# A change to a kernel

A Trainium2 kernel in raw Bass. Each change is traced through the code before it is run; then its result is given, and at the end why.

## The inputs

From the reference program:

~~~python
D_MODEL = 1024
BATCH = 1
SEQ = 256
DEPTH = 2
N_MEM = 256
D_MIX = D_MODEL
CONV_HEADS = 4
CONV_DIM = D_MIX // 4
CONV_WIDTH = 3
REC_HEADS = 4
REC_DIM = D_MIX // 2
REC_HEAD_DIM = REC_DIM // REC_HEADS
REC_EXPAND = 128
REC_FDIM = REC_HEADS * REC_EXPAND
CHUNK = 64
POOL_DIM = D_MIX - CONV_DIM - REC_DIM
POOL_WINDOWS = (2, 4, 8, 16)
POOL_GROUP = POOL_DIM // len(POOL_WINDOWS)
D_IN = 3 * CONV_DIM + 2 * REC_FDIM + 2 * REC_DIM + POOL_DIM
CA_HEADS = 4
CA_HEAD_DIM = D_MODEL // CA_HEADS
D_FF = 2816
ALPHA = (2.0 * DEPTH) ** 0.25
BETA = (8.0 * DEPTH) ** -0.25
LN_EPS = 1e-5
RMS_EPS = 1e-6
DEPTH_2 = 1
PLE_DIM = 256
LRU_WIDTH = D_MODEL
LRU_BLOCKS = 8
LRU_BLOCK = LRU_WIDTH // LRU_BLOCKS
CONV_WIDTH_2 = 4
LRU_C = 8.0
LRU_A_MIN = 0.9
LRU_A_MAX = 0.999
GLA_HEADS = 4
GLA_DK = D_MODEL // 2 // GLA_HEADS
GLA_DV = D_MODEL // GLA_HEADS
GLA_RANK = 16
GLA_TAU = 16.0
GLA_CHUNK = 64
N_EXPERTS = 32
TOP_K = 4
D_FF_2 = D_MODEL
SWIGLU_LIMIT = 7.0
SWIGLU_ALPHA = 1.702
def setup_inputs(seed=0):
    out = dict(first_inputs(seed))
    for name, value in second_inputs(seed + 1).items():
        if name != "x":
            out[name + "_2"] = value
    return out
def setup_inputs(seed=0):
    import zlib
    import numpy as np
    out = dict(_drawn_inputs(seed))
    spreads = {}
    factors = {'rec_norm_g': 4.74,
     'pool_scale': 3.691,
     'ln2_g_2': 8.66,
     'ln2_b_2': 8.146,
     'w_ple_gate_2': 23.656,
     'b_ple_gate_2': 200.0,
     'p_2': 5.97,
     'w_ple_2': 5.932}
    for name, (base, spread) in spreads.items():
        noise = np.random.default_rng([zlib.crc32(name.encode()), seed]).standard_normal(out[name].shape)
        drawn = base * np.exp(spread * noise) if base else spread * noise
        out[name] = __import__('jax').numpy.asarray(drawn.astype(out[name].dtype))
    for name, factor in factors.items():
        out[name] = (out[name] * factor).astype(out[name].dtype)
    return out
~~~

## The kernel

This version passes the check below. Parts that the changes do not touch are left out, as marked.

~~~python
from contextlib import ExitStack, contextmanager
import numpy as np
import concourse.bass as bass
from concourse import mybir
F32 = mybir.dt.float32
F32R = mybir.dt.float32r
U8 = mybir.dt.uint8
ALU = mybir.AluOpType
ACT = mybir.ActivationFunctionType
AX = mybir.AxisListType
P = 128
T = 256
TT = T // P
D = 1024
DT = D // P
LAYERS = 2
FF = 2816
CH = 256
NCH = FF // CH
RING = 12
SLOT = 2048
ALPHA = (2.0 * LAYERS) ** 0.25
ALPHA2 = 2.0 ** 0.25
LN_EPS = 1e-5
# ... lines 25 to 37 left out
Q, K, PR, SU, FQ, FK, AA, AX_, V, Y = 0, 1024, 2048, 3072, 4096, 5120, 6144, 7168, 7680, 9728
# ... lines 39 to 41 left out
WORK = 20804
# ... lines 43 to 47 left out
SPARE = RING + len(EXTRA)
# ... lines 49 to 66 left out
    def __init__(self, book, sem, key, unit=1):
        self.book, self.sem, self.key, self.unit = book, sem, key, unit
        self.n, self.loops = 0, []
    def add(self, name):
        self.n += 1
        assert (self.key, name) not in self.book.place, (self.key, name)
        self.book.place[self.key, name] = (self.n, tuple(self.loops))
        return self.sem
    def at(self, name, plus=0, **iters):
        if self.book.old_place is None:
            return 1
        n, loops = self.book.old_place[self.key, name]
        v = plus + n
        for loop in loops:
            per = self.book.old_per[self.key, loop]
            it = iters[loop] if loop in iters else self.book.iters[loop]
            if per and not (isinstance(it, int) and it == 0):
                v = v + it * per
        return v * self.unit
@contextmanager
def counted(book, eng, name, n, lines, also=None):
# ... lines 88 to 135 left out
ORDER_MIX2 = ("xa1", "xa2", "xa3", "q0", "q1", "k0", "k1", "v0", "v1", "v2", "v3", "go0", "go1", "go2", "go3",
              "mb0", "mb1", "mb2", "mb3", "ga0", "ga1", "ga2", "ga3", "ma0", "ma1", "ma2", "ma3")
def ffn_order(tag):
    out = [(tag, "up", 0)] if tag != ("f1", 0) else []
    for c in range(1, 9):
        out += [(tag, "gate", c), (tag, "up", c), (tag, "down", c - 1)]
    out += [(tag, what, c) for c in (9, 10) for what in ("gate", "up")]
# ... lines 143 to 145 left out
    for L in range(LAYERS):
# ... lines 147 to 150 left out
def program(nc, book, a):
    book.iters = {}
    with ExitStack() as ctx:
        def sb(name, shape, dt=F32):
            return ctx.enter_context(nc.sbuf_tensor(name, shape, dt))
        def line(name, unit=1):
            return Line(book, ctx.enter_context(nc.semaphore(name)), name, unit)
        with nc.sbuf_tensor("ring", [P, RING, SLOT], F32) as ring, nc.sbuf_tensor("work", [P, WORK], F32) as work:
# ... lines 159 to 162 left out
        work_halves, at = {}, 0
        for off, size in ((HDH, 1536), (HDL, 1536), (MEMH, 2048)):
            if off > at:
                sb(f"between{off}", [P, off - at])
            work_halves[off] = sb(f"work_halves{off}", [P, size], F32R)
            at = off + size
# ... lines 169 to 171 left out
        hT = sb("hT", [P, DT, T])
        ident = sb("ident", [P, P])
        ones = sb("ones", [P, P])
# ... lines 175 to 187 left out
        epsc = sb("epsc", [P, 3])
# ... lines 189 to 192 left out
        ps = ctx.enter_context(nc.psum_tensor("ps", [P, 8, 512], F32))
        loaded = [line(f"loaded{s}", 16) for s in range(SPARE + 2)]
        used = [line(f"used{s}") for s in range(SPARE + 2)]
        emptied = [line(f"emptied{b}") for b in range(8)]
        pe_full = line("pe_full")
        act_done = line("act_done")
        dve_done = line("dve_done")
        pool_done = line("pool_done")
        hi_done = line("hi_done")
        lo_done = line("lo_done")
        sel_ready = line("sel_ready")
        h_ready = line("h_ready")
        x_in = [line(f"x_in{t}", 16) for t in range(TT)]
        lnp_in = line("lnp_in", 16)
        prm = line("param_loads", 16)
        tables = line("tables", 16)
        ple_in = line("ple_in", 16)
        bias_in = line("bias_in", 16)
        out_done = line("out_done", 16)
        passed = ctx.enter_context(nc.semaphore("passed"))
        slot_of = book.slots
        order = split_order()
        place_of = {name: n for n, name in enumerate(order)}
        half_split = {"xa1"} | {name for L in range(LAYERS) for name in
                                (("rf1", L), ("cq1", L), (("f1", L), "up", 0), (("f2", L), "up", 0))}
        def w(off, size, shape=None, **kw):
            v = work[:, off:off + size]
# ... lines 220 to 231 left out
        x_both = x_halves[:].rearrange("p (k s t) -> p s k t", s=2, k=DT)
        xh, xl = x_both[:, 0, :, :], x_both[:, 1, :, :]
        mh = work_halves[MEMH][:].rearrange("p (k t) -> p k t", k=DT)
        ml = ring_halves[ML][:].rearrange("p (k t) -> p k t", k=DT)
# ... lines 236 to 241 left out
        def second_half(tile, name):
            if name in half_split:
                return tile.rearrange("p (k n) -> p k n", k=DT)[:, :, P:CH]
# ... lines 245 to 248 left out
        def t_bank(tag, t):
            first = 4 + 2 * t if tag[0] == "B" else 2 * t if tag[0] != 1 else 2 - 2 * t
            return first
# ... lines 252 to 275 left out
        def cell(s):
            if s >= SPARE:
                return spare[:, s - SPARE, :]
            return ring[:, s, :] if s < RING else w(EXTRA[s - RING], SLOT)
# ... lines 280 to 288 left out
        def gate_high_free(eng, j):
            for what, n in (("u", DT), ("d", 4)):
                for k in range(n):
                    if slot_of.get(weight(LAST, what, k)) == GATE_HIGH[j]:
                        slot_used(eng, weight(LAST, what, k))
        gut = hT[:].rearrange("p k t -> p (k t)")
        rows_of = gut[:, 1024:1536]
        def slot_used(eng, name, plus=0, **iters):
            s = slot_of[name]
            eng.wait_ge(used[s].sem, used[s].at(name, plus + 1, **iters))
        def plain(eng):
            eng.sem_inc(passed, 1)
        block = ctx.enter_context(nc.Block())
        @block.sync
# ... lines 303 to 311 stand in the diff
                used[s].add(name)
                loaded[s].add(name)
                slot_of[name] = s
                n = 1
                for x in src.shape[1:]:
                    n *= x
                dst = ring[0:part, s, 0:n]
                if shape:
                    dst = dst.rearrange(shape, **kw)
                sp.wait_ge(used[s].sem, used[s].at(name))
                sp.dma_start(dst, src).then_inc(loaded[s].sem, 16)
            def load_pair(name, second, src):
                n = pos[0] % len(CELLS)
                pos[0] += 2
                s, s2 = CELLS[n], CELLS[n + 1]
                loaded[s].add(name)
                for x, i in ((name, s), (second, s2)):
                    used[i].add(x)
                    slot_of[x] = i
                    sp.wait_ge(used[i].sem, used[i].at(x))
                    plain(sp)
                if s < RING:
                    sp.dma_start(ring[:, s:s + 2, :].rearrange("p s n -> p (s n)"), src).then_inc(loaded[s].sem, 16)
# ... lines 335 to 346 left out
                sp.dma_start(dst, src.rearrange("p (s n) -> p s n", s=2)).then_inc(loaded[s].sem, 16)
            def load_spare(name, second, src):
                loaded[SPARE].add(name)
                for x, i in ((name, SPARE), (second, SPARE + 1)):
                    used[i].add(x)
                    slot_of[x] = i
                sp.dma_start(spare[:], src.rearrange("p (s n) -> p s n", s=2)).then_inc(loaded[SPARE].sem, 16)
            def columns(wt, c0):
                return wt.rearrange("(k p) n -> p k n", p=P)[:, :, c0:c0 + CH]
            def rows(wt, k0, n=2):
                return wt.rearrange("(k p) n -> p k n", p=P)[:, k0:k0 + n, :]
# ... lines 358 to 363 left out
            def params():
                sp.dma_start(cnt[:], a["c_cnt"]).then_inc(prm.add("cnt"), 16)
                sp.dma_start(brout[:], a["b_router_2"]).then_inc(prm.add("brout"), 16)
                def row(name, b, at):
                    src = a[name]
                    flat = {1: "a -> a", 2: "a n -> (a n)", 3: "a b n -> (a b n)"}[len(src.shape)]
                    v = src.rearrange(flat).rearrange("(r n) -> r n", n=P)
# ... lines 371 to 377 left out
                for nm, at in COLS_EVEN_ODD.items():
                    sp.dma_start(work[at:at + 4, Y + 384:Y + 640], a[nm].rearrange("a (k n) -> (a k) n", n=CH))\
# ... lines 380 to 388 left out
                            .then_inc(prm.add("all" if (L, g) == (LAYERS - 1, 3) else ("wpool", L, g)), 16)
            lng, lnb = (a[x].rearrange("l j n -> (l j) n") for x in ("ln_g", "ln_b"))
            def ffn(tag, wg, wu, wd):
                L = tag[1]
                g, u = (x.rearrange("l (k p) n -> p l k n", p=P) for x in (wg, wu))
                d = wd.rearrange("l (k p) n -> p l k n", p=P)
                opening = tag == ("f1", 0)
                def gate(c):
                    load((tag, "gate", c), g[:, L, :, c * CH:c * CH + CH], "p (k n) -> p k n", k=DT)
                def up(c):
# ... lines 399 to 405 stand in the diff
                    ln_params((2, L), lng, lnb, L * 4 + 2)
                for c in range(1, 9):
                    gate(c)
                    if (opening, c) == (True, 2):
                        params()
                    up(c)
                    if (opening, c) == (True, 2):
                        load("mem", a["mem"].rearrange("a (t p) n -> p (a t) n", p=P), "p (t n) -> p t n", t=TT)
                    if (opening, c) == (True, 4):
                        load("mask", a["c_mask"].rearrange("p l t -> p (l t)"), None)
                    down(c - 1)
                ln_params((0 if tag[0] == "f1" else 3, L), lng, lnb, L * 4 + (0 if tag[0] == "f1" else 3))
                for c in (9, 10):
                    gate(c)
# ... lines 420 to 422 left out
            for L in range(LAYERS):
# ... lines 424 to 427 left out
                def win_cols(name, c0):
                    load((name, L), win[:, L, :, c0:c0 + CH], "p (k n) -> p k n", k=DT)
                def full_cols(name, nm, c0):
                    load((name, L), wl(nm)[:, L, :, c0:c0 + CH], "p (k n) -> p k n", k=DT)
                def full_rows(name, nm, k0):
                    load((name, L), wl(nm)[:, L, k0:k0 + 2, :], "p (k n) -> p k n", k=2)
# ... lines 434 to 438 left out
                for j in range(4):
                    full_cols(f"ck{j}", "ca_k", CH * j)
# ... lines 441 to 444 left out
                for j, k0 in enumerate((0, 6, 2, 4)):
                    full_rows(f"wo{j}", "w_out", k0)
                sp.wait_ge(pe_full.sem, pe_full.at(("ms", "r", 1, L)))
                ln_params((1, L), lng, lnb, L * 4 + 1)
                for j in range(4):
                    full_cols(f"cq{j}", "ca_q", CH * j)
# ... lines 451 to 454 left out
            def cols2(name, c0):
                load(name, columns(win2, c0), "p (k n) -> p k n", k=DT)
            for j in range(4):
                cols2(f"xa{j}", CH * j)
            load("glr", win2.rearrange("(k p) n -> p k n", p=P)[:, :, 5120:5136], "p (k n) -> p k n", k=DT)
            for j in range(2):
                cols2(f"q{j}", 2048 + CH * j)
            cols2("k0", 2560)
            load("lrur", a["lru_w_r_2"].rearrange("a g c d -> c (a g) d"), "p (g d) -> p g d", g=8)
            cols2("k1", 2560 + CH)
# ... lines 465 to 468 left out
            load("glg", a["gla_w_gate_2"].rearrange("a r n -> (a r) n"), None, part=16)
# ... lines 470 to 473 left out
            for j in range(4):
                cols2(f"go{j}", 4096 + CH * j)
            for j in range(4):
                cols2(f"mb{j}", 6160 + CH * j)
            for j in range(4):
                cols2(f"ga{j}", 1024 + CH * j)
# ... lines 480 to 487 left out
            for j in range(4):
                cols2(f"ma{j}", 5136 + CH * j)
# ... lines 490 to 500 left out
            def bias_loads(dst, name):
                src = a["b_down_2"].rearrange("a e n -> (a e) n")
                for g in range(4):
                    sp.dma_start(dst[32 * g:32 * g + 32], src[:, 512 * (g % 2):512 * (g % 2) + 512])\
                        .then_inc(bias_in.add((name, g) if g < 3 else name), 16)
            def expert_up(i, e):
                for k in range(0, DT, 2):
# ... lines 508 to 514 left out
            pos[0] = 0
# ... lines 516 to 519 left out
            with counted(book, sp, "e", TURNS, loaded + used) as e:
# ... lines 521 to 525 left out
            pos[0], size[0] = GATE_FIRST, RING
            load("bpg", a["b_ple_gate_2"], None, part=1)
# ... lines 528 to 530 left out
            s = pos[0] % RING
            used[s].add("last norm")
            slot_of["last norm"] = s
            sp.wait_ge(used[s].sem, used[s].at("last norm"))
            for i, x in enumerate(("ln2_g_2", "ln2_b_2")):
                sp.dma_start(ring[:, s, i * D:i * D + D], a[x][0:1, :].to_broadcast([P, D]))\
                    .then_inc(loaded[s].add("last norm" if i else "last norm scale"), 16)
# ... lines 538 to 543 left out
        def _(pe):
            for s in range(SPARE + 2):
                pe.sem_inc(used[s].sem, 1)
            for b in range(8):
                pe.sem_inc(emptied[b].sem, 1)
            def open_bank(b, name):
                emptied[b].add(name)
                pe.wait_ge(emptied[b].sem, emptied[b].at(name))
            def evacuated(b, name):
                pe.wait_ge(emptied[b].sem, emptied[b].at(name, 1))
            def arrived(name, plus=0):
                s = slot_of[name]
                pe.wait_ge(loaded[s].sem, loaded[s].at(name, plus))
                return s
            def release(mm, name):
                mm.then_inc(used[slot_of[name]].sem, 1)
            def full(mm, name):
                mm.then_inc(pe_full.add(name), 1)
            def column_strip(name, bank, pt, xhigh=xh, xlow=xl):
                high, low = high_of(name), ring_halves[slot_of[name]]
                for k in range(DT):
                    o = k * CH + pt * P
                    for n, (wt, x) in enumerate(((high, xhigh), (high, xlow), (low, xhigh))):
                        mm = pe.matmul(ps[:, bank, pt * T:pt * T + T], wt[:, o:o + P], x[:, k, :],
                                       start=(k == 0 and n == 0), stop=(k == DT - 1 and n == 2))
                return mm
            def by_columns(name, bank, xhigh=xh, xlow=xl):
                open_bank(bank, name)
                pe.wait_ge(lo_done.sem, lo_done.at(name))
                for pt in range(2):
                    mm = column_strip(name, bank, pt, xhigh, xlow)
                release(mm, name)
            def by_columns_wide(name, banks):
# ... lines 577 to 579 left out
                high, low = high_of(name), ring_halves[slot_of[name]]
                for pt, b in enumerate(banks):
                    for k in range(DT):
                        o = k * CH + pt * P
                        parts = [(high, ps[:, b, :], x_both[:, :, k, :]), (low, ps[:, b, 0:T], xh[:, k, :])]
                        for n, (wt, out, x) in enumerate(parts if k < DT - 1 else parts[::-1]):
                            mm = pe.matmul(out, wt[:, o:o + P], x, start=(k == 0 and n == 0),
                                           stop=(k == DT - 1 and n == 1))
                release(mm, name)
            def rows_part(name, lhs, kk, t, start=False, stop=False, halves_of=(0, 1)):
                high, low = high_of(name), ring_halves[slot_of[name]]
# ... lines 591 to 597 left out
            def by_rows(name, lhs, start=False, stop=False, opening=None, t0_event=None):
                pe.wait_ge(lo_done.sem, lo_done.at(name))
                for t in range(TT):
                    if opening:
                        open_bank(4 + 2 * t, opening)
                        open_bank(5 + 2 * t, opening)
# ... lines 604 to 607 left out
                release(mm, name)
            def halves(k0, xhigh=xh, xlow=xl):
                return lambda kk, t: tuple(x[:, k0 + kk, t * P:t * P + P] for x in (xhigh, xlow))
            def strip(tag, k):
                return bass.ds(CH * (k // 2) + k % 2, P, step=2) if tag[0] == "A" else slice(k * P, k * P + P)
            def transposes(tag, t, src):
                b = t_bank(tag, t)
                open_bank(b, ("T", tag, t))
                open_bank(b + 1, ("T", tag, t))
                for k in range(DT):
                    if tag != ("x",) and k == 0:
                        pe.wait_ge(dve_done.sem, dve_done.at(("hn half", tag, t)))
                    if tag != ("x",) and k == 4:
                        normed(tag, t)
                    mm = pe.transpose(ps[:, b + k // 4, (k % 4) * P:(k % 4) * P + P], src[:, t, strip(tag, k)],
                                      ident[:])
                full(mm, ("T", tag, t))
            def normed(tag, t):
                pe.wait_ge(dve_done.sem, dve_done.at(("hn", tag, t)))
            def turned_copied(tag, t):
                for b in range(2):
                    evacuated(t_bank(tag, t) + b, ("T", tag, t))
            def tail(tag, parts):
# ... lines 631 to 645 left out
                for i, (name, lhs, ready) in enumerate(parts):
                    if i == 2:
                        transposes(tag, 0, hn)
                        release(last_part(name, lhs, 1), name)
# ... lines 650 to 652 left out
                    release(mm, name)
            def first_pair(tag, pair):
                (a_name, a_bank), (b_name, b_bank) = pair
                def half(name, bank, t, pts):
                    for pt in pts:
                        for k in range(DT):
                            o = k * CH + pt * P
                            mm = pe.matmul(ps[:, bank, pt * T + t * P:pt * T + t * P + P],
                                           ring[:, slot_of[name], o:o + P], hT[:, k, t * P:t * P + P],
                                           start=(k == 0), stop=(k == DT - 1))
                    return mm
                turned_copied(tag, 0)
                open_bank(a_bank, a_name)
                arrived(a_name)
# ... lines 667 to 669 left out
                arrived(b_name)
                half(b_name, b_bank, 0, (0,))
                turned_copied(tag, 1)
                release(half(a_name, a_bank, 1, (0, 1)), a_name)
# ... lines 674 to 676 left out
                release(column_strip(b_name, b_bank, 1), b_name)
            def whole_columns(name, bank):
                open_bank(bank, name)
                s = arrived(name)
                for pt in range(2):
                    for k in range(DT):
                        mm = pe.matmul(ps[:, bank, pt * T:pt * T + T],
                                       ring[:, s, k * CH + pt * P:k * CH + pt * P + P], hT[:, k, :],
                                       start=(k == 0), stop=(k == DT - 1))
                release(mm, name)
            def split_inputs(tag):
                pe.wait_ge(dve_done.sem, dve_done.at(("xlow", tag, 1)))
# ... lines 689 to 695 stand in the diff
                if opening:
                    split_inputs(before)
                def gate_up(c):
                    by_columns_wide((tag, "gate", c), (2, 3))
                    by_columns_wide((tag, "up", c), (0, 1))
                def hid(c):
                    def lhs(kk, t):
                        o = kk * T + t * P
                        return hidden_high(c)[:, o:o + P], hidden_low(c)[:, o:o + P]
                    return lhs
                def hid_ready(c):
                    pe.wait_ge(dve_done.sem, dve_done.at(("hidden", tag, c)))
                def turn_memory(t):
                    s = arrived("mem")
# ... lines 710 to 712 left out
                    for k in range(DT):
                        mm = pe.transpose(ps[:, b + k // 4, (k % 4) * P:(k % 4) * P + P],
                                          ring[:, s, t * D + k * P:t * D + k * P + P], ident[:])
                    if t == 0:
                        full(mm, ("T", "mem", 0))
                    else:
                        release(mm, "mem")
                for c in range(1, 9):
                    gate_up(c)
                    if opening and c == 2:
                        turn_memory(0)
                    if opening and c == 5:
# ... lines 725 to 734 left out
                    by_rows((tag, "down", c - 1), hid(c - 1), start=(c == 1), opening=("acc", tag) if c == 1 else None)
                    if opening and c == 2:
# ... lines 737 to 780 left out
            def mix(L):
# ... lines 782 to 796 left out
                for j in range(2):
                    name = (f"ri{j}", L)
                    pe.wait_ge(lo_done.sem, lo_done.at(name))
                    high, low = high_of(name), ring_halves[slot_of[name]]
# ... lines 801 to 810 left out
                    release(mm, name)
# ... lines 812 to 827 left out
                by_rows(("cv0", L), halves(0, mh, ml), start=True, opening=("cv", L))
                for j in range(2):
                    open_bank(j, ("ms", "r", j, L))
                    pe.wait_ge(act_done.sem, act_done.at(("sq", r, j)))
                    mm = pe.matmul(ps[:, j, :], ones[:], work[:, PR + 512 * j:PR + 512 * j + 512], start=True, stop=True)
# ... lines 833 to 838 left out
                by_rows(("wo0", L), halves(0), start=True, opening=("wo", L))
                tail((1, L), [((f"wo{j}", L), halves(k0), lambda k0=k0: y_ready(k0 // 2))
                              for j, k0 in ((1, 6), (2, 2), (3, 4))])
            def cross_attention(L):
# ... lines 843 to 880 left out
                turn(1, 5)
                weighted(0, 4, 6)
                weighted(1, 5, 7)
                scores(3)
                mixed_ready(0, 6)
                by_rows(("co0", L), halves(0), start=True, opening=("co", L))
                turn(2, 2)
                turn(3, 3)
                weighted(2, 2, 0)
# ... lines 890 to 901 stand in the diff
                cross_attention(L)
                ffn(("f2", L), (2, L), (3, L))
            first_pair((3, LAYERS - 1), (("xa0", 0), ("xa1", 1)))
            by_columns("xa2", 2)
            by_columns("xa3", 3)
            open_bank(0, "glr")
            s = arrived("glr")
            for k in range(DT):
                mm = pe.matmul(ps[0:16, 0, 0:T], ring[:, s, k * 16:k * 16 + 16], hT[:, k, :],
                               start=(k == 0), stop=(k == DT - 1))
            release(mm, "glr")
            by_columns("q0", 1)
            by_columns("q1", 2)
            by_columns("k0", 3)
            def lru(which, js, banks):
                s = arrived("lru" + which)
                for j, b in zip(js, banks):
                    open_bank(b, ("lru", which, j))
                    for kk in range(2):
                        g = 2 * j + kk
                        mm = pe.matmul(ps[:, b, kk * T:kk * T + T], ring[:, s, g * P:g * P + P],
# ... lines 923 to 925 left out
                if js[-1] == 3:
                    release(mm, "lru" + which)
# ... lines 928 to 931 left out
            by_rows("v0", halves(0), start=True, opening="v")
            evacuated(0, "glr")
            s = arrived("glg")
            for j in range(2):
                open_bank(2 + j, ("zg", j))
                for kk in range(2):
                    c0 = (2 * j + kk) * P
                    mm = pe.matmul(ps[:, 2 + j, kk * T:kk * T + T], ring[0:16, s, c0:c0 + P], work[0:16, FQ:FQ + T],
# ... lines 940 to 942 left out
            release(mm, "glg")
# ... lines 944 to 952 left out
            evacuated(3, "k0")
# ... lines 954 to 964 left out
            for j in range(2):
                open_bank(6 + j, ("ms", "g", j))
                for hh in range(2):
                    pe.wait_ge(act_done.sem, act_done.at(("sq", "g", 2 * j + hh)))
                    for uu in range(2):
                        u = 2 * (2 * j + hh) + uu
                        mm = pe.matmul(ps[:, 6 + j, hh * T:hh * T + T], ones[:], work[:, PR + u * T:PR + u * T + T],
# ... lines 972 to 977 left out
            def w2o_part(j, kk, t, halves_of=(0, 1)):
                s = slot_of[f"w2o{j}"]
                for half in halves_of:
                    mm = pe.matmul(ps[:, acc_bank(after, t) + half, :], yT[:, 2 * j + kk, t * P:t * P + P],
                                   ring[:, s, kk * D + half * 512:kk * D + half * 512 + 512],
                                   start=(j == 0 and kk == 0), stop=(j == 3 and kk == 1))
                return mm
            def y_part(j):
                arrived(f"w2o{j}")
# ... lines 987 to 994 left out
            release(mm, "w2o0")
# ... lines 996 to 1008 left out
            for j in (1, 2):
                for kk in range(2):
                    mm = w2o_part(j, kk, 1)
                release(mm, f"w2o{j}")
            transposes(after, 0, hn)
            release(w2o_last(1), "w2o3")
            def router(t):
                turned_copied(after, t)
                open_bank(2 * t, ("router", t))
                pe.matmul(ps[:, 2 * t, 0:32], ones[0:1, :], brout[0:1, :], start=True, stop=False)
                for k in range(DT):
                    mm = pe.matmul(ps[:, 2 * t, 0:32], hT[:, k, t * P:t * P + P], w(ROUTER + k * 32, 32),
                                   start=False, stop=(k == DT - 1))
# ... lines 1022 to 1030 left out
            turned_copied(after, 0)
# ... lines 1032 to 1049 left out
            open_bank(0, "pos")
# ... lines 1051 to 1053 left out
            for o, terms in ((64, [(ones[:], chosen[0]), (ones[:], chosen[1])]), (0, [(before, chosen[0])]),
                             (32, [(ones[:], chosen[0]), (before, chosen[1])])):
                for i, (lhs, rhs) in enumerate(terms):
                    mm = pe.matmul(ps[:, 0, o:o + 32], lhs, rhs, start=(i == 0), stop=(i == len(terms) - 1))
            full(mm, "pos")
# ... lines 1059 to 1076 left out
            def whole_rows(name, lhs, is_first, is_last, here=False):
                s = slot_of[name] if here else arrived(name)
# ... lines 1079 to 1084 left out
                mm.then_inc(used[s].sem, 1)
# ... lines 1086 to 1092 left out
            def combine(name):
                for t in range(TT):
                    for half in range(2):
                        lo = half * CAP
                        mm = pe.matmul(ps[:, 4 + 2 * t + half, :], work[lo:lo + CAP, GGT + t * P:GGT + t * P + P],
                                       work[lo:lo + CAP, YS:YS + 512], start=False, stop=False,
                                       skip_group_check=True)
# ... lines 1100 to 1103 left out
            def few():
                def last_biases():
                    evacuated(1, "gT")
                    pe.wait_ge(bias_in.sem, bias_in.at("last"))
                    for t in range(TT):
                        for half in range(2):
                            pe.matmul(ps[:, 4 + 2 * t + half, :], group(work, t, half)[:, GT:GT + P],
                                      group(spare, t, half)[:, 0, 0:512], start=False, stop=False,
                                      skip_group_check=True)
                def gate_up(ph):
                    for x in range(2):
                        open_bank(x, (ph, "gu", x))
                    def gate_up_half(k, x):
                        s = slot_of[weight(ph, "u", k)]
                        for lo, c0 in ((0, 0), (CAP, D)):
                            mm = pe.matmul(ps[lo:lo + CAP, x, :], work[:, XG + k * CAP:XG + k * CAP + CAP],
                                           cell(s)[:, c0 + 512 * x:c0 + 512 * x + 512],
                                           start=(k == 0), stop=(k == DT - 1))
                        return mm
                    for k in range(DT - 2):
                        if (ph, k) == (LAST, 4):
                            combine_last()
                        if k % 2 == 0:
                            arrived(weight(ph, "u", k))
                        for x in range(2):
                            mm = gate_up_half(k, x)
                        release(mm, weight(ph, "u", k))
                    arrived(weight(ph, "u", DT - 2))
                    for x in range(2):
                        for k in (DT - 2, DT - 1):
                            if (ph, x, k) == (LAST, 1, DT - 1):
                                turned(LAST, 0)
                            mm = gate_up_half(k, x)
                            if x:
                                release(mm, weight(ph, "u", k))
                            elif k == DT - 1:
# ... lines 1140 to 1144 left out
                def rows_turned(name, turned_name):
                    evacuated(2, name)
                    open_bank(0, turned_name)
                    for b in range(4):
                        mm = pe.transpose(ps[:, 0, b * P:b * P + P],
                                          rows_of[:, bass.ds(CH * (b // 2) + b % 2, P, step=2)], ident[:])
# ... lines 1151 to 1165 left out
                def down(ph):
                    open_bank(3, (ph, "y"))
                    for j in range(4):
# ... lines 1169 to 1179 left out
                        mm.then_inc(used[s].sem, 1)
# ... lines 1181 to 1211 left out
            def many():
                def gate_up(ph, j):
                    for what, bank, c0 in (("g", 2 * (j % 2), 0), ("u", 2 * (j % 2) + 1, D)):
                        open_bank(bank, (ph, "all", what, j))
                        for pt in range(2):
                            o = c0 + 512 * (j // 2) + 2 * (j % 2) + pt
                            for k in range(DT):
# ... lines 1219 to 1223 left out
                                if (j, what, pt) == (3, "u", 1):
                                    mm.then_inc(used[s].sem, 1)
# ... lines 1226 to 1257 left out
            def gate_bias(branch, b):
# ... lines 1259 to 1262 left out
                if b == 4:
                    mm.then_inc(used[row].sem, 1)
# ... lines 1265 to 1278 left out
            def gate_projection(branch):
# ... lines 1280 to 1289 left out
                def turned_part(t, j):
                    if j in (0, 2):
                        line = dve_done if j else act_done
                        pe.wait_ge(line.sem, line.at(("turned", last, t, j)))
# ... lines 1294 to 1298 left out
                def split_turned(t):
                    pe.wait_ge(dve_done.sem, dve_done.at(("gate low", t, branch)))
# ... lines 1301 to 1340 left out
        def _(act):
            def done(ins, name):
                ins.then_inc(act_done.add(name), 1)
            def mine(name):
                act.wait_ge(act_done.sem, act_done.at(name))
            def copy_out(bank, dst, src=None):
                nc.scalar.copy(dst, ps[:, bank, :] if src is None else src).then_inc(emptied[bank].sem, 1)
# ... lines 1348 to 1351 left out
            def high(name):
                s = slot_of[name]
                act.wait_ge(loaded[s].sem, loaded[s].at(name))
# ... lines 1355 to 1397 left out
            def ffn(tag):
                opening = tag == ("f1", 0)
# ... lines 1400 to 1467 left out
            def roots(names, n, eps, bank=0):
                for j, name in enumerate(names):
                    pe_group(name)
                    nc.scalar.activation(work[:, Q + 512 * j:Q + 512 * j + 512], ps[:, bank + j, :], ACT.Sqrt,
                                         bias=epsc[:, eps:eps + 1], scale=1.0 / n).then_inc(emptied[bank + j].sem, 1)
# ... lines 1473 to 1763 left out
            def gated(branch):
# ... lines 1765 to 1775 left out
                def pg_high(j):
                    s = slot_of[f"pg{j}"]
                    gate_high_free(act, j)
                    act.wait_ge(loaded[s].sem, loaded[s].at(f"pg{j}"))
# ... lines 1780 to 1816 left out
        def _(dve):
            v = nc.vector
            links = [0]
            def done(ins, name):
                ins.then_inc(dve_done.add(name), 1)
# ... lines 1822 to 1902 left out
            def ffn(tag):
                opening = tag == ("f1", 0)
                def high_side(what, c):
                    act_event(("low side", what, tag, c))
                    at, b = (FQ, 2) if what == "gate" else (FK, 0)
                    for pt in range(2):
                        x = w(at + 512 * (c % 2) + pt * T, T)
                        v.tensor_tensor(x, x, ps[:, b + pt, 0:T], ALU.add).then_inc(emptied[b + pt].sem, 1)
                def up(c):
                    gate, x = w(FQ + 512 * (c % 2), 512), w(FK + 512 * (c % 2), 512)
                    if c == 0:
                        slot_used(dve, (tag, "up", 0))
                        bank_empty(0, (tag, "gate", 0))
                        v.scalar_tensor_tensor(out=x, in0=gate, scalar=0.5, in1=ps[:, 1, :], op0=ALU.mult,
# ... lines 1917 to 1922 left out
                    done(v.scalar_tensor_tensor(out=x, in0=gate, scalar=0.5, in1=x, op0=ALU.mult, op1=ALU.mult),
# ... lines 1924 to 1938 left out
                if not opening:
                    next_low((tag, "up", 0))
                for c in range(1, 11):
                    high_side("gate", c)
                    next_low((tag, "gate", c))
# ... lines 1944 to 1946 left out
                    if opening and c == 2:
                        memory_low(0)
                    if opening and c == 4:
                        s = slot_of["mask"]
                        dve.wait_ge(loaded[s].sem, loaded[s].at("mask"))
                        v.tensor_copy(mask[:].rearrange("p l t -> p (l t)"), ring[:, s, 0:1024])\
                            .then_inc(used[s].sem, 1)
                    if opening and c == 5:
# ... lines 1955 to 1959 left out
                    if opening and c == 7:
# ... lines 1961 to 1969 left out
                    if opening and c == 8:
# ... lines 1971 to 1978 left out
                    if opening and c == 2:
# ... lines 1980 to 1983 left out
            def factors(tag, lv):
                n = 1 << (lv - 1)
                (_, q1), (k0, _), (_, p1), (s0, _) = (splits(o, n) for o in (Q, K, PR, SU))
# ... lines 1987 to 1990 left out
                done(v.tensor_tensor(fk0, k0, s0, ALU.mult), ("F", tag, lv))
            def advance(tag, lv):
                n = 1 << (lv - 1)
                nb = 1024 // (2 * n)
                (p0, p1), (s0, _) = splits(PR, n), splits(SU, n)
# ... lines 1996 to 2079 left out
            def cross_attention(L):
# ... lines 2081 to 2101 left out
                next_low(("cq2", L))
                normalise(1)
                negmax(2)
                normalise(2)
                mixed_low(0, 6)
                mixed_low(1, 7)
                negmax(3)
                normalise(3)
                next_low(("cq3", L))
# ... lines 2111 to 2117 stand in the diff
            done(ins, "zeros")
            for t in range(TT):
                evac_T(("x",), t)
            for t in range(TT):
                x_low(("x",), t)
            for name in order[0:3]:
                low(name)
            for L in range(LAYERS):
                ffn(("f1", L))
# ... lines 2127 to 2153 left out
            for nm in ("xa3", "q0", "q1", "k0", "k1"):
# ... lines 2155 to 2179 left out
            done(v.memset(w(SU, 1024), 1.0), "ones")
# ... lines 2181 to 2183 left out
            bank_empty(3, "k0")
            mine("ones")
# ... lines 2186 to 2286 left out
            pe_group("pos")
# ... lines 2288 to 2290 left out
            bank_empty(0, "pos")
# ... lines 2292 to 2302 left out
            def select(i, name):
                for t in range(TT):
                    pos, chosen, _ = of_expert(i, t)
                    ins = v.tensor_scalar(w(GS + t * CAP, CAP), w(IOTA, CAP), pos, chosen, ALU.is_equal, ALU.mult)
                ins.then_inc(sel_ready.add(name), 1)
            select(0, "sel0")
            def few():
                def expert(ph, e):
                    dve.wait_ge(pe_full.sem, pe_full.at((ph, "gut", 0), -1))
                    for t in range(TT):
                        pos, _, gate = of_expert(e, t)
                        ins = v.tensor_scalar(w(GG + t * P, P), w(IOTA, P), pos, gate, ALU.is_equal, ALU.mult)
# ... lines 2315 to 2346 left out
            def many():
# ... lines 2348 to 2351 left out
                def swish(ph, e, j):
# ... lines 2353 to 2363 left out
                    else:
                        slot_used(dve, weight(ph, "u", DT - 1))
# ... lines 2366 to 2392 left out
            def finish(branch):
# ... lines 2394 to 2408 left out
                        dve.wait_ge(emptied[b].sem, emptied[b].at(("T", last, t)))
# ... lines 2410 to 2413 left out
                            dve.wait_ge(emptied[b].sem, emptied[b].at(("T", last, t)))
# ... lines 2415 to 2476 left out
                dve.wait_ge(loaded[s].sem, loaded[s].at("last norm"))
# ... lines 2478 to 2502 left out
        def _(pool):
            g = nc.gpsimd
            def done(ins, name):
                ins.then_inc(pool_done.add(name), 1)
# ... lines 2507 to 2522 left out
            pool.wait_ge(x_in[0].sem, x_in[0].at("x"))
            pool.wait_ge(x_in[1].sem, x_in[1].at("x"))
# ... lines 2525 to 2594 left out
    for _ in range(3):
# ... lines 2596 to 2603 left out
~~~

## The check

Each version is built for the chip and then run in the instruction-level simulator with its race detector on. The run must end, and the outputs must be finite and agree with the reference within bounds. A version can fail by a data race, a semaphore race, a deadlock, NaN or inf, wrong values, a read of memory that it has not written, or a refusal by the build. The simulator fills memory that was never written with NaN and refuses most reads of bytes that still belong to an earlier tile.

## Change 1, to the kernel above

~~~diff
--- before.py
+++ after.py
@@ -303,9 +303,19 @@
         def _(sp):
             xin = a["x"].rearrange("a (t p) n -> p (a t) n", p=P)
             sp.dma_start(ident[:], a["c_ident"]).then_inc(x_in[0].add("ident"), 16)
-            for t in range(TT):
-                sp.dma_start(h[:, t, :], xin[:, t, :]).then_inc(x_in[t].add("x"), 16)
+            sp.dma_start(h[:, 0, :], xin[:, 0, :]).then_inc(x_in[0].add("x"), 16)
             pos, size = [0], [WH]
+            def opening_tile(name, src):
+                s = pos[0] % size[0]
+                pos[0] += 1
+                used[s].add(name)
+                slot_of[name] = s
+                sp.wait_ge(used[s].sem, used[s].at(name))
+                for x in range(2):
+                    sp.dma_start(ring[:, s, x * 1024:x * 1024 + 1024].rearrange("p (k n) -> p k n", n=CH),
+                                 src[:, 4 * x:4 * x + 4, :]).then_inc(loaded[s].add(name if x else (name, "first")), 16)
+                    if x == 0:
+                        sp.dma_start(h[:, 1, :], xin[:, 1, :]).then_inc(x_in[1].add("x"), 16)
             def load(name, src, shape, part=P, **kw):
                 s = pos[0] % size[0]
                 pos[0] += 1
@@ -399,7 +409,10 @@
                     load((tag, "up", c), u[:, L, :, c * CH:c * CH + CH], "p (k n) -> p k n", k=DT)
                 def down(c):
                     load((tag, "down", c), d[:, L, 2 * c:2 * c + 2, :], "p (k n) -> p k n", k=2)
-                gate(0)
+                if opening:
+                    opening_tile((tag, "gate", 0), g[:, L, :, 0:CH])
+                else:
+                    gate(0)
                 up(0)
                 if tag[0] == "f2":
                     sp.wait_ge(pe_full.sem, pe_full.at(("sc", 3, L)))
@@ -689,7 +702,7 @@
             def ffn(tag, before, after):
                 opening = before == ("x",)
                 if opening:
-                    whole_columns((tag, "gate", 0), 0)
+                    opening_columns((tag, "gate", 0))
                     whole_columns((tag, "up", 0), 1)
                 else:
                     first_pair(before, (((tag, "gate", 0), 0), ((tag, "up", 0), 1)))
@@ -890,12 +903,35 @@
                 weighted(3, 3, 1)
                 tail((2, L), [((f"co{j}", L), halves(2 * j), lambda j=j: mixed_ready(j, {1: 7, 2: 0, 3: 1}[j]))
                               for j in (1, 2, 3)])
+            def filled(n):
+                for _ in range(n):
+                    pe.matmul(ps[:, 6, 0:P], ones[:], ones[:], start=True, stop=True)
+            def opening_columns(name):
+                def part(t, k0):
+                    for pt in range(2):
+                        for k in range(k0, k0 + 4):
+                            o = pt * T + t * P
+                            mm = pe.matmul(ps[:, 0, o:o + P], ring[:, s, k * CH + pt * P:k * CH + pt * P + P],
+                                           hT[:, k, t * P:t * P + P], start=((t, pt, k) == (0, 0, 0)), stop=(k == DT - 1),
+                                           skip_group_check=True)
+                    return mm
+                turned_copied(("x",), 0)
+                open_bank(0, name)
+                s = slot_of[name]
+                pe.wait_ge(loaded[s].sem, loaded[s].at((name, "first")))
+                part(0, 0)
+                pe.wait_ge(x_in[1].sem, x_in[1].at("x"))
+                transposes(("x",), 1, h)
+                arrived(name)
+                part(0, 4)
+                turned_copied(("x",), 1)
+                part(1, 0)
+                release(part(1, 4), name)
+            pe.wait_ge(dve_done.sem, dve_done.at("warm"))
+            filled(8)
             pe.wait_ge(x_in[0].sem, x_in[0].at("x"))
             transposes(("x",), 0, h)
-            pe.wait_ge(x_in[1].sem, x_in[1].at("x"))
-            transposes(("x",), 1, h)
-            turned_copied(("x",), 0)
-            turned_copied(("x",), 1)
+            filled(2)
             for L in range(LAYERS):
                 ffn(("f1", L), ("x",) if L == 0 else (3, L - 1), (0, L))
                 mix(L)
@@ -2111,7 +2147,8 @@
                 mixed_low(2, 0)
                 mixed_low(3, 1)
                 next_low(("co0", L))
-            for ins in (v.memset(ones[:], 1.0), v.memset(epsc[:, 0:1], LN_EPS), v.memset(epsc[:, 1:2], 1e-6),
+            done(v.memset(ones[:], 1.0), "warm")
+            for ins in (v.memset(epsc[:, 0:1], LN_EPS), v.memset(epsc[:, 1:2], 1e-6),
                         v.memset(epsc[:, 2:3], 1.0), v.memset(wpool[:], 0.0), v.memset(w(AA, 1024), 0.0),
                         v.memset(w(UP, 516), 0.0), v.memset(w(PU, 544), 0.0)):
                 pass
~~~

### Trace

1. The hunks, in order.
 - Sync, start: `h[:, 0, :]` is loaded on `x_in[0]`. The new `opening_tile` loads one ring slot as two DMAs, each adding 16 to `loaded[s]`, and issues the `h[:, 1, :]` load on `x_in[1]` between them.
 - Sync `ffn`: `gate(0)` becomes `opening_tile` when `opening` holds, that is for ("f1", 0).
 - PE `ffn`: `whole_columns` for gate 0 becomes `opening_columns`, on bank 0.
 - PE start: `filled` writes bank 6, columns 0:128. `opening_columns` interleaves the x transposes of t=1 (banks 2, 3) with gate 0. There is a new wait on `dve_done` "warm".
 - DVE: the memset of `ones` gets its own increment, "warm", ahead of the other memsets.

2. x loads. `x_in[0]` still gets "ident" (n=1) and "x" (n=2), so `x_in[0].at("x")` is 32, the total of both DMAs. `x_in[1]` gets one DMA, so its wait is 16, again the total. PE waits for 32 before `transposes(("x",), 0, h)` and for `x_in[1]` before the transposes of t=1. Both waits ask for every increment issued so far on their line, so no mixture of partial increments can satisfy them early. These close.

3. Shapes of `opening_tile`. The destination `ring[:, s, x*1024 : x*1024+1024]` viewed with n=256 is [128, 4, 256]. The source `g[:, L, :, 0:CH]` is [128, 8, 256], cut to `[:, 4*x:4*x+4, :]`, which is also [128, 4, 256]. The first piece holds k=0..3 in columns 0:1024 and the second k=4..7 in 1024:2048. PE reads at `k * CH + pt * P`, with a largest end of 3·256+128+128 = 1024 for k≤3. The split agrees with the reads.

4. Counts on slot s. `pos` is `[0]`, so this is the first tile, s=0. `used[0].add(name)` gives n=1 and sync waits for 1, met by PE's initial `pe.sem_inc(used[s].sem, 1)`. `release(part(1, 4), name)` increments it once, as `whole_columns` did. `loaded[0]` is added twice: `(name, "first")` has n=1 and value 16, and `name` has n=2 and value 32. Later tiles in slot 0 start at 48 through `Line.add`, so their waits move along.

5. Can the wait for 16 be met by the wrong DMA? PE does `pe.wait_ge(loaded[s].sem, loaded[s].at((name, "first")))`, which is `loaded[0]` ≥ 16, then `part(0, 0)` reads ring columns 0:1024. On sync the order is: first half with `.then_inc(loaded[s]..., 16)`, the `h[:, 1, :]` DMA, second half with `.then_inc` on the same `loaded[s]`, 16. Between the two halves there is no `wait_ge`. Both are therefore in flight together on one semaphore.

6. Does queue order close step 5? The Trainium skill's DMA page says a DMA runs on up to 16 engines that finish independently, each posting its own +1. It also says that two in-flight DMAs sharing one semaphore let an intermediate wait pass before the first has landed. With 128 partitions outermost, k is 16 for both halves. A possible schedule is ten engines done with the first half and six of those ten also done with the second: the count is 16 while six engines' share of the first half is missing. The `h` DMA between them makes that less likely but orders nothing. `part(0, 0)` would then read ring bytes still being written.

7. Is the intermediate wait guarded by anything else on PE? Before it stand `turned_copied(("x",), 0)` and `open_bank(0, name)`. These depend on `x_in[0]`, on the T transposes and on their evacuation; none depends on the first half of gate 0. So the wait for 16 is the only guard, and different increments can meet it. The printed passing code that puts several DMAs on one line, such as "last norm scale" with "last norm", shows a wait on the last name ("last norm"). The new wait is an intermediate one. This is a semaphore race, and the data race on the ring tile follows from it.

8. The second wait, `arrived(name)`, is for 32, the sum of both DMAs, so it is sound.

9. PSUM bits in `opening_columns`. Does a single `start` serve four regions? The start matmul is (t, pt, k) = (0, 0, 0), writing columns 0:128 of bank 0. It clears the bits of the whole 2 KiB bank on all quadrants. Then o=256 (t=0, pt=1), o=128 and o=384 (t=1) each meet clear bits at k=0, overwrite, and accumulate through k=7. `part(0, 4)` continues the columns of t=0. No second start occurs in bank 0. Transposes of t=1 go to `t_bank` = 2, so banks 2 and 3 only. The values come out right.

10. Banks and waits. `turned_copied(("x",), 0)` waits for banks 0 and 1 to be evacuated and `open_bank(0, name)` then needs `emptied[0]` ≥ 2, which the same evacuation gives. `turned_copied(("x",), 1)` precedes `part(1, 0)`, so `hT[:, k, 128:256]` is ready. DVE's `evac_T(("x",), 0)` comes before t=1 in its loop, so PE waiting on t=0 before issuing the transposes of t=1 makes no cycle in the printed lines. ACT's share, if any, is left out.

11. `filled`. It reads `ones`, written by DVE and awaited through "warm". It writes bank 6 with start and stop both true; nothing reads it there. Later users of bank 6 on PE come in program order, and matmuls complete in order. The operands are F32 in SBUF and the output is 128 columns in PSUM, which is legal. "zeros" now has one count more, resolved by name, so it still covers `ones`.

12. Weighing. Shapes, PSUM accumulation, slot counts and the order of transposes all hold. The one fault is the wait for 16 on `loaded[0]` while two DMAs can both raise it. A deadlock or a bad value has no line behind it. The forecast is that the race detector will refuse the wait on `(name, "first")` as a semaphore race.

Verdict before the run: it fails with a semaphore race (chance of passing: 8 in 100).

### Result

The version failed with a semaphore race.

~~~text
SemaphoreRace: PE (I-942) waits for semaphore $100 loaded0 >= 16, which can be met by SP (I-55) (incremented it to 16) and also by SP (I-57) (incremented it to 32): on hardware the wait may pass after either.
~~~

## Trying a fix

Steps 5 to 7 found this: $100 is `loaded0`, SP I-55 and I-57 are the two halves in `opening_tile`, and PE I-942 is the wait for `(name, "first")`. The first half needs its own semaphore; no other printed wait added by the change repeats the slip.

~~~diff
--- before.py
+++ after.py
@@ -209,4 +209,5 @@
         ple_in = line("ple_in", 16)
         bias_in = line("bias_in", 16)
+        first_half = line("first_half", 16)
         out_done = line("out_done", 16)
         passed = ctx.enter_context(nc.semaphore("passed"))
@@ -314,5 +315,5 @@
                 for x in range(2):
                     sp.dma_start(ring[:, s, x * 1024:x * 1024 + 1024].rearrange("p (k n) -> p k n", n=CH),
-                                 src[:, 4 * x:4 * x + 4, :]).then_inc(loaded[s].add(name if x else (name, "first")), 16)
+                                 src[:, 4 * x:4 * x + 4, :]).then_inc(loaded[s].add(name) if x else first_half.add(name), 16)
                     if x == 0:
                         sp.dma_start(h[:, 1, :], xin[:, 1, :]).then_inc(x_in[1].add("x"), 16)
@@ -919,5 +920,5 @@
                 open_bank(0, name)
                 s = slot_of[name]
-                pe.wait_ge(loaded[s].sem, loaded[s].at((name, "first")))
+                pe.wait_ge(first_half.sem, first_half.at(name))
                 part(0, 0)
                 pe.wait_ge(x_in[1].sem, x_in[1].at("x"))
~~~

Each half now completes on its own line: `first_half` reaches 16 from one DMA only, and `loaded[0]` counts 16 for the second half. PE waits for both before its release of slot 0, so later loads stay ordered. The patch takes one more semaphore and no SBUF. Left-out early work on ACT or DVE might still clash with the new order of transposes, which the first fault could have hidden, but that looks unlikely. Chance of passing: 86 in 100.

The patched version passed the check.

The pass confirms that a separate line, `first_half`, for the first half closes the semaphore race; a chip run was not made. This is a cure: the split into two DMAs, the early `part(0, 0)` and the overlap with the transposes all stay, at the price of one more semaphore. The forecast's worry about left-out work on ACT or DVE did not come true in the simulator.

## Why change 1 failed

Where DMAs raise the semaphore, as here, a wait for at least a count is safe from an increment that it does not count only if that increment is ordered after the wait or after the counted ones. The second half was ordered after neither. The Trainium skill's DMA page reports stale reads on trn2 from this cause, so a run on the chip could go wrong too, through weights read before they have landed; this kernel was not run there. Before the change, one DMA filled the tile and its wait was for the full 16.

The trace in hindsight. The forecast before the run was right, and by the reported cause. Steps 5 to 7 decided it, and the schedule of step 6 recounts: ten units plus six make 16, with six engines' share of the first half missing.

The data race on the ring tile in step 7 was not reported; it rests on the printed code, in which only the wait for 16 stands between the first half and `part(0, 0)`. Steps 9 to 11 cleared the bank 0 accumulation, the transposes of t=1, bank 6 and "warm"; the patched version keeps those lines, so in the simulator they hold. Step 10 left ACT's part open, as those lines are not printed; the simulator's pass shows no cycle there.

To carry over. For a wait on a semaphore that several DMAs raise, as when one load is split so that the consumer can start on the first piece, check that every increment which the wait does not count is ordered after the wait or after the counted increments. Where one is ordered after neither, give each piece its own semaphore or wait for the total; a count below the total of those in flight does not show which piece has landed.
